# A change to a kernel

A Trainium2 kernel in Tile for eight cores. Each change is traced through the code before it is run; then its result is given, and at the end why.

## The inputs

From the reference program:

~~~python
D_MODEL = 1024
BATCH = 1
SEQ = 256
DEPTH = 2
CTX_LEN = 256
GRID_W = 64
ATTN_WIDTH = D_MODEL // 2
RWKV_WIDTH = D_MODEL - ATTN_WIDTH
ATTN_QK_DIM = 64
ATTN_V_DIM = 2 * ATTN_QK_DIM
ATTN_HEADS = ATTN_WIDTH // ATTN_V_DIM
ROPE_THETA = 10000.0
Q_BLOCK = 128
SUBLN_EPS = 1e-5
RWKV_HEAD = 64
RWKV_HEADS = RWKV_WIDTH // RWKV_HEAD
DECAY_LORA = 32
AAA_LORA = 32
MV_LORA = 32
GATE_LORA = 96
LNX_EPS = 64e-5
IN_SIZES = (ATTN_WIDTH, ATTN_WIDTH, ATTN_WIDTH,
            RWKV_WIDTH, RWKV_WIDTH, RWKV_WIDTH,
            2 * DECAY_LORA, 2 * AAA_LORA, GATE_LORA)
N_IN = sum(IN_SIZES)
D_FF = 2816
N_EXPERTS = 8
TOP_K = 2
D_FF_EXPERT = 3584
NORM_EPS = 1e-6
kernel_name = "hybrid_diffattn_rwkv7_moe_dit"
~~~

The reference program's inputs, by name, type and shape, before any split over the cores:

~~~text
x: bfloat16 [1, 256, 1024]
c: bfloat16 [1, 1024]
ctx: bfloat16 [1, 256, 1024]
c_ctx: bfloat16 [1024]
ada_w: bfloat16 [2, 1024, 6144]
ada_b: bfloat16 [2, 6144]
norm1_g: bfloat16 [2, 1024]
norm2_g: bfloat16 [2, 1024]
w_in: bfloat16 [2, 1024, 3296]
w_out: bfloat16 [2, 1024, 1024]
diff_lambda: bfloat16 [2, 4, 64]
subln_g: bfloat16 [2, 128]
rwkv_mu: bfloat16 [2, 3, 2, 512]
rwkv_w0: bfloat16 [2, 2, 512]
rwkv_w2: bfloat16 [2, 2, 32, 512]
rwkv_a0: bfloat16 [2, 2, 512]
rwkv_a2: bfloat16 [2, 2, 32, 512]
rwkv_v0: bfloat16 [1, 512]
rwkv_v1: bfloat16 [1, 512, 32]
rwkv_v2: bfloat16 [1, 32, 512]
rwkv_g2: bfloat16 [2, 96, 512]
rwkv_k_k: bfloat16 [2, 512]
rwkv_k_a: bfloat16 [2, 512]
rwkv_r_k: bfloat16 [2, 512]
lnx_w: bfloat16 [2, 512]
lnx_b: bfloat16 [2, 512]
ffn_w1: bfloat16 [1, 1024, 2816]
ffn_w3: bfloat16 [1, 1024, 2816]
ffn_w2: bfloat16 [1, 2816, 1024]
router_w: bfloat16 [1, 1024, 8]
exp_w1: bfloat16 [1, 8, 1024, 3584]
exp_w3: bfloat16 [1, 8, 1024, 3584]
exp_w2: bfloat16 [1, 8, 3584, 1024]
final_g: bfloat16 [1024]
~~~

## The kernel

This version passes the check below. Parts that the changes do not touch are left out, as marked.

~~~python
import contextlib
import math
import ml_dtypes
import numpy as np
import concourse.bass as bass
from concourse import mybir
BF = mybir.dt.bfloat16
HF = mybir.dt.float16
F32 = mybir.dt.float32
F32R = mybir.dt.float32r
I32 = mybir.dt.int32
A = mybir.AluOpType
F = mybir.ActivationFunctionType
AX = mybir.AxisListType
GROUPS = [list(range(8))]
KAPPA = -math.exp(-0.5)
HEADS8 = ("core_a", "core_b", "hbm")
def input_shard_spec():
    s = HEADS8
    return {
        "rwkv_w0": (None, None, s),
        "rwkv_w2": (None, None, None, s),
        "rwkv_a0": (None, None, s),
        "rwkv_a2": (None, None, None, s),
        "rwkv_v0": (None, s),
        "rwkv_v2": (None, None, s),
        "rwkv_g2": (None, None, s),
        "rwkv_k_k": (None, s),
        "rwkv_k_a": (None, s),
        "rwkv_r_k": (None, s),
        "lnx_w": (None, s),
        "lnx_b": (None, s),
        "ffn_w1": (None, None, s),
        "ffn_w3": (None, None, s),
        "ffn_w2": (None, s, None),
# ... lines 36 to 39 left out
def _tables():
    p = np.arange(128)
    P, Q = np.meshgrid(p, p, indexing="ij")
    chunk = (P // 64) == (Q // 64)
    blk = (P // 16) == (Q // 16)
    lt, le, gt, ge = P < Q, P <= Q, P > Q, P >= Q
    mfull = np.stack([np.stack([lt & chunk, le & chunk]), np.stack([gt & chunk, ge & chunk])])
    m16t = np.stack([lt & blk, gt & blk])
    m16 = np.stack([gt & blk, lt & blk])
    ml = np.stack([gt & chunk & ~blk, lt & chunk & ~blk])
    ident = np.eye(128)
    rot = np.zeros((128, 128))
    for b in range(0, 128, 32):
        for j in range(16):
            rot[b + j + 16, b + j] = -1.0
# ... lines 55 to 69 stand in the diff
    ]
    bft = np.concatenate([c.astype(np.float32) for c in cols], axis=1)
    inv = 10000.0 ** (-np.arange(0, 32, 2, dtype=np.float32) / 32)
    t = np.arange(256)
    row, col = (t // 64).astype(np.float32), (t % 64).astype(np.float32)
# ... lines 75 to 82 stand in the diff
    def __init__(self, tc, ins, outs):
        self.tc, self.nc, self.ins, self.out = tc, tc.nc, ins, outs[0]
        self.n = 0
        self.stack = contextlib.ExitStack()
    def T(self, pool, shape, dt, tag, bufs=None):
        self.n += 1
        key = (getattr(pool, "name", id(pool)), tag)
        kw = {} if bufs is None else {"bufs": bufs}
        return pool.tile(list(shape), dt, name=f"{tag}_{self.n}", tag=tag, **kw)
    def PS(self, tag, shape=(128, 512), dt=F32, bufs=None):
        bufs = {"n0": 3, "n1": 3}.get(tag, bufs)
        return self.T(self.psum, shape, dt, tag, bufs)
    def exchange(self, out, in_, sems=1, **kw):
        tc = self.tc
        with tc.collective(replica_groups=GROUPS, shared_outs=[out], sems=1) as cc:
            (s,) = cc.sems
            inc = cc.remote_dma_broadcast_einops(out, in_, remote_sem=s, **kw)
            cc.wait_inc(s, inc, acquire=[out])
    def gather(self, out, in_):
        self.exchange(out, in_, repeat="R p f -> S p R f")
    def a2a(self, out, in_):
        self.exchange(out, in_, rearrange="R P S F -> S P R F")
    def newton(self, pool, src, rows, n, scale, eps, floor=None):
# ... lines 106 to 111 left out
        if floor is None:
            v.tensor_scalar(out=X, in0=src, scalar1=scale, scalar2=eps, op0=A.mult, op1=A.add)
        else:
            v.tensor_scalar(out=X, in0=src, scalar1=scale, scalar2=floor, op0=A.mult, op1=A.max)
# ... lines 116 to 122 left out
    def rsqrt_bcast(self, pool, stat_mms, ntok, ncol, scale, eps, floor=None, tag="n0"):
        nc = self.nc
        st = self.PS(tag)
        for j in range(ncol):
            pairs = stat_mms(j)
            for i, (l, r) in enumerate(pairs):
                nc.tensor.matmul(st[:ntok, j : j + 1], lhsT=l, rhs=r, start=i == 0, stop=i == len(pairs) - 1)
        y = self.newton(pool, st[:ntok, 0:ncol], ntok, ncol, scale, eps, floor)
        dg = self.T(pool, [128, ncol, ntok], F32R, f"dg{ncol}_{ntok}", 1)
        for j in range(ncol):
            nc.vector.tensor_scalar(out=dg[:ntok, j, :], in0=self.idf[:ntok, 0:ntok], scalar1=y[:ntok, j : j + 1], scalar2=None, op0=A.mult)
        b = self.PS(tag)
        nc.tensor.matmul(b[:, 0 : ncol * ntok], lhsT=self.onesr[:ntok, :], rhs=dg[:ntok].rearrange("p a b -> p (a b)"), start=True, stop=True)
        return b
    def run(self):
        tc = self.tc
        with tc.sbuf_pool(name="per", bufs=1) as per:
            self.per = per
            with tc.psum_pool(name="ps", bufs=2) as psum:
                self.psum = psum
                with tc.sbuf_pool(name="ffn", bufs=1) as self.ffnp:
                    with tc.sbuf_pool(name="l0", bufs=1) as self.wp:
                        adap = tc.sbuf_pool(name="adap", bufs=1, side="right")
                        self.adap = adap.__enter__()
                        with tc.sbuf_pool(name="emb", bufs=1) as self.emb:
                            self.setup()
                        def between():
                            self.setup2()
                            adap.__exit__(None, None, None)
                            self.wl1 = self.enter(tc.sbuf_pool(name="wl1", bufs=1, side="right"))
                            self.load_layer1()
                        with tc.sbuf_pool(name="m0", bufs=1) as pool:
                            rcv, na = self.mixer(0, pool, between)
                            self.wout(0, pool, rcv, na)
                    self.ewp = self.enter(tc.sbuf_pool(name="ewp", bufs=1, side="right"))
                    self.expert_prefetch()
                    self.layer0()
                self.layer1()
            self.moe()
            self.combine()
# ... lines 163 to 170 stand in the diff
        pid = nc.sync.partition_id()
# ... lines 172 to 258 stand in the diff
        mu = ph[:, 0:12].rearrange("p (j a) -> p j a", a=2)
        v.tensor_tensor(out=der[:, 0:6], in0=mu[:, :, 0], in1=mu[:, :, 1], op=A.add)
        v.tensor_scalar(out=der[:, 0:6], in0=der[:, 0:6], scalar1=-1.0, scalar2=1.0, op0=A.mult, op1=A.add)
        v.tensor_scalar(out=der[:, 6:10], in0=pc[:, 58:62], scalar1=0.5, scalar2=None, op0=A.mult)
        v.tensor_scalar(out=der[:, 10:12], in0=ph[:, 14:16], scalar1=0.5, scalar2=None, op0=A.mult)
        v.tensor_scalar(out=der[:, 12:14], in0=ph[:, 14:16], scalar1=-0.5, scalar2=1.0, op0=A.mult, op1=A.add)
        v.tensor_scalar(out=der[:, 14:15], in0=ph[:, 18:19], scalar1=0.5, scalar2=None, op0=A.mult)
        li = [0.8 - 0.6 * math.exp(-0.3 * l) for l in range(2)]
        for l in range(2):
            v.tensor_scalar(out=der[:, 16 + l : 17 + l], in0=pc[:, 56 + l : 57 + l], scalar1=1.0 - li[l], scalar2=None, op0=A.mult)
# ... lines 269 to 278 stand in the diff
        nlam = T(per, [128, 2], F32, "nlam")
        lsv = ls[:].rearrange("p (l a) -> p l a", a=2)
        v.tensor_tensor(out=nlam[:], in0=lsv[:, :, 1], in1=lsv[:, :, 0], op=A.subtract)
# ... lines 282 to 321 stand in the diff
        mv = pc[:, 62:70].rearrange("p (a q) -> p a q", a=2)
        dv = T(self.adap, [128, 4, 96], HF, "dv")
        c0v = T(self.adap, [128, 4], F32, "c0v")
        v.tensor_tensor(out=c0v[:], in0=mv[:, 0, :], in1=mv[:, 1, :], op=A.add)
        v.tensor_scalar(out=c0v[:], in0=c0v[:], scalar1=-1.0, scalar2=1.0, op0=A.mult, op1=A.add)
        for j, co in enumerate((c0v[:], mv[:, 0, :], mv[:, 1, :])):
            nc.gpsimd.tensor_tensor(out=dv[:, :, 32 * j : 32 * j + 32], in0=v1[:], in1=co.unsqueeze(2).to_broadcast([128, 4, 32]), op=A.mult)
        wvt = T(self.adap, [128, 4, 128], BF, "wvt")
        tp = self.PS("pj", (128, 512), BF)
        for q in range(4):
            nc.tensor.transpose(tp[:, q * 128 : q * 128 + 128], wvr[:, q * 128 : q * 128 + 128], self.idb)
        nc.scalar.copy(out=wvt[:].rearrange("p q n -> p (q n)"), in_=tp[:])
        ep = self.PS("pj")
        for q in range(4):
            nc.tensor.matmul(ep[:, 0:96], lhsT=wvt[:, q, :], rhs=dv[:, q, :], start=q == 0, stop=q == 3)
        nc.scalar.copy(out=pay2[:, 20:68].bitcast(HF), in_=ep[:, 0:96])
        self.gather(rc2[:], pay2[:])
        for j in range(4):
            v.tensor_tensor(
                out=M[:, 0, 2:6].rearrange("p t k s -> p (t k) s").rearrange("p (r j) s -> p r j s", j=4)[:, :, j, :],
                in0=rc2[:, :, 2 * j : 2 * j + 2],
                in1=ab[:, 16:48].rearrange("p (r j) -> p r j", j=4)[:, :, j].unsqueeze(2).to_broadcast([128, 8, 2]),
                op=A.add,
            )
        for j in range(6):
            v.tensor_tensor(
                out=M[:, 1].rearrange("p t k s -> p (t k) s").rearrange("p (r j) s -> p r j s", j=6)[:, :, j, :],
                in0=rc2[:, :, 8 + 2 * j : 10 + 2 * j],
                in1=ab[:, 48:96].rearrange("p (r j) -> p r j", j=6)[:, :, j].unsqueeze(2).to_broadcast([128, 8, 2]),
                op=A.add,
            )
        em = T(self.per, [128, 8, 96], HF, "em")
        nc.gpsimd.tensor_copy(out=em[:], in_=rc2[:, :, 20:68].bitcast(HF))
        self.em = em
        self.coef(0, 1)
# ... lines 357 to 363 stand in the diff
    def expert_prefetch(self):
        self.ew = [self.ins[f"exp_w{i}"][0, 0] for i in (1, 3, 2)]
        self.ew1 = []
        self.msnd = self.T(self.ewp, [128, 8, 8, 32], BF, "msnd")
        for f in range(5):
            w = self.T(self.ewp, [128, 8, 512], BF, f"ew1_{f}")
            self.load(w[:], self.ew[0].rearrange("(k p) n -> p k n", p=128)[:, :, f * 512 : f * 512 + 512])
            self.ew1.append(w)
    def coef(self, l, which):
        nc = self.nc
        M, g = self.M, (self.g1, self.g2)[which]
        a = self.T(self.per, [128, 8, 2], F32, f"coef{l}{which}")
        nc.vector.tensor_scalar(out=a[:], in0=M[:, l, 3 * which + 1], scalar1=1.0, scalar2=None, op0=A.add)
        nc.vector.tensor_tensor(out=a[:], in0=a[:], in1=g[:, 8 * l : 8 * l + 8].unsqueeze(2).to_broadcast([128, 8, 2]), op=A.mult)
        self.AB[l, which] = (a, M[:, l, 3 * which])
    def modmm(self, sc, ada, t0, nt, dst):
        nc = self.nc
        ps = self.PS("pj")
        for j in range(nt):
            for k in range(8):
# ... lines 384 to 427 stand in the diff
        junk = T(self.emb, [128, 1024], BF, "junk", 2)
        for i in range(4):
            nc.scalar.activation(out=junk[:], in_=xall[:, i, :], func=F.Square, accum_out=ss[:, i : i + 1])
        rs = self.newton(self.emb, ss[:], 128, 4, 1.0 / 1024, 1e-6)
        xnT = T(self.emb, [128, 8, 512], HF, "xnT")
        for i in range(4):
            xn = T(self.emb, [128, 1024], HF, "xn", 2)
            nc.vector.tensor_scalar(out=xn[:], in0=xall[:, i, :], scalar1=rs[:, i : i + 1], scalar2=None, op0=A.mult)
            tp = self.PS(f"n{i % 2}", (128, 8, 128), HF)
            for k in range(8):
                nc.tensor.transpose(tp[:, k, :], xn[:, k * 128 : k * 128 + 128], self.idh)
            if i % 2:
                nc.vector.tensor_copy(out=xnT[:, :, i * 128 : i * 128 + 128], in_=tp[:])
            else:
# ... lines 442 to 450 stand in the diff
        tp = self.PS("n0", (128, 8, 64), BF)
        for k in range(8):
# ... lines 453 to 458 stand in the diff
        w = self.win[l]
        wt = (lambda k: w[:, k, c0 : c0 + m]) if c0 >= 0 else (lambda k: self.em[:, k, :])
        if halves:
            for s in range(2):
                for k in range(8):
                    nc.tensor.matmul(ps[64 * s : 64 * s + m, 0:256], lhsT=wt(k), rhs=self.h(k, s), start=k == 0, stop=k == 7)
        else:
            for k in range(8):
                nc.tensor.matmul(ps[:m, lo:512], lhsT=wt(k), rhs=self.hall(k) if lo == 0 else self.h(k, 1), start=k == 0, stop=k == 7)
        return ps
    def attn_proj(self, l, st):
        nc, wk, T = self.nc, self.wk, self.T
        v = nc.vector
        ps = self.proj(l, 0, 128)
        if l == 0:
            nc.scalar.copy(out=st["qT"][:, 0:256], in_=ps[0:64, 0:256])
        nc.scalar.copy(out=st["kT"][:, 0:256], in_=ps[64:128, 0:256])
        qk = T(wk, [128, 256], HF, "qk")
        nc.scalar.copy(out=qk[:], in_=ps[:, 256:512])
        rp = self.PS("pj")
        nc.tensor.matmul(rp[:, 0:256], lhsT=self.rotm, rhs=qk[:], start=True, stop=True)
        t1 = T(wk, [128, 256], F32, "rt1")
        t2 = T(wk, [128, 256], F32, "rt2")
        v.tensor_tensor(out=t1[:], in0=ps[:, 256:512], in1=self.cos, op=A.mult)
        v.tensor_tensor(out=t2[:], in0=rp[:, 0:256], in1=self.sin, op=A.mult)
        nc.gpsimd.tensor_tensor(out=st["qT"][:, 256:512], in0=t1[0:64], in1=t2[0:64], op=A.add)
        nc.gpsimd.tensor_tensor(out=st["kT"][:, 256:512], in0=t1[64:128], in1=t2[64:128], op=A.add)
# ... lines 486 to 488 left out
        nc.scalar.copy(out=vT[:], in_=vp[:])
        yield
        tp = self.PS("pj", (128, 512), HF)
        for i in range(4):
            nc.tensor.transpose(tp[:, i * 128 : i * 128 + 128], vT[:, i * 128 : i * 128 + 128], self.idh)
        nc.scalar.copy(out=st["V"][:], in_=tp[:])
        yield
    def attn(self, l, st, s, snd):
        nc, wk, T = self.nc, self.wk, self.T
# ... lines 498 to 500 left out
        for i in range(2):
            qi = 2 * s + i
            sp = self.PS("pj")
            nc.tensor.matmul(sp[:, 0 : nk * 128], lhsT=st["qT"][:, qi * 128 : qi * 128 + 128], rhs=st["kT"][:, 0 : nk * 128], start=True, stop=True)
            mx = T(wk, [128, 1], F32, "amx", 2)
            v.tensor_reduce(out=mx[:], in_=sp[:, 0 : nk * 128], axis=AX.X, op=A.max)
# ... lines 507 to 509 left out
            nc.scalar.activation(out=pr[:, 0 : nk * 128], in_=sp[:, 0 : nk * 128], func=F.Exp, scale=0.125, bias=mx[:], accum_out=sm[:])
            v.reciprocal(out=sm[:], in_=sm[:])
            dg = T(wk, [128, 128], HF, "adg", 2)
            v.tensor_scalar(out=dg[:], in0=self.idf, scalar1=sm[:], scalar2=None, op0=A.mult)
            yield
            tp = self.PS("pj")
# ... lines 516 to 518 left out
            nc.scalar.copy(out=pt[:, 0 : nk * 128], in_=tp[:, 0 : nk * 128])
            yield
            op = self.PS("pj")
            for j in range(nk):
                nc.tensor.matmul(op[:, 0:128], lhsT=st["V"][:, j, :], rhs=pt[:, j * 128 : j * 128 + 128], start=j == 0, stop=j == nk - 1)
            nc.scalar.copy(out=snd[:, 4 * i : 4 * i + 4, off : off + 32], in_=op[:, 0:128].rearrange("p (r t) -> p r t", t=32))
            yield
    def mix(self, ps, rows, l, j, dst, lo=0, hi=512):
        nc, ph, der = self.nc, self.ph, self.der
        c = 6 * l + 2 * j
        nc.scalar.activation(out=dst[:, lo:hi], in_=ps[:rows, lo:hi], func=F.Copy, scale=der[:rows, 3 * l + j : 3 * l + j + 1])
        d3 = dst[:, lo:hi].rearrange("p (s t) -> p s t", t=256)
        p3 = ps[:rows, lo:hi].rearrange("p (s t) -> p s t", t=256)
        nc.vector.scalar_tensor_tensor(out=d3[:, :, 1:256], in0=p3[:, :, 0:255], scalar=ph[:rows, c : c + 1], in1=d3[:, :, 1:256], op0=A.mult, op1=A.add)
        nc.vector.scalar_tensor_tensor(out=d3[:, :, 0:255], in0=p3[:, :, 1:256], scalar=ph[:rows, c + 1 : c + 2], in1=d3[:, :, 0:255], op0=A.mult, op1=A.add)
    def rwkv_prep(self, l, R):
        nc, wk, T = self.nc, self.wk, self.T
        v, ph, der = nc.vector, self.ph, self.der
# ... lines 537 to 539 left out
        def W(tag, dt=F32, rows=128, n=512):
            return T(wk, [rows, n], dt, tag, 1)
        psl = self.proj(l, 448, 128)
        lo = W("lo", HF)
        nc.scalar.activation(out=lo[0:64, :], in_=psl[0:64, :], func=F.Tanh)
        v.tensor_copy(out=lo[64:128, :], in_=psl[64:128, :])
        psk = self.proj(l, 256, 128)
        lp = [self.PS("n0"), self.PS("n1")]
        for j in range(2):
            nc.tensor.matmul(lp[j][:], lhsT=self.lora[l][:, 128 * j : 128 * j + 128], rhs=lo[:], start=True, stop=True)
        sg, tha = W("sg"), W("tha")
        nc.scalar.activation(out=sg[:], in_=lp[0][:], func=F.Tanh, scale=0.5, bias=der[:, 6 + l : 7 + l])
        k = W("k")
        self.mix(psk, 128, l, 1, k)
        nc.scalar.activation(out=tha[:], in_=lp[1][:], func=F.Tanh, scale=0.5, bias=der[:, 8 + l : 9 + l])
        v.tensor_scalar(out=sg[:], in0=sg[:], scalar1=0.5, scalar2=0.5, op0=A.mult, op1=A.add)
        E = W("E")
        v.tensor_tensor_scan(out=E[0:64, :], data0=self.smask[0:64, :], data1=sg[0:64, :], initial=0.0, op0=A.mult, op1=A.add)
        v.tensor_tensor_scan(out=E[64:128, ::-1], data0=self.smask[64:128, ::-1], data1=sg[64:128, ::-1], initial=0.0, op0=A.mult, op1=A.add)
        sq = W("sq", BF)
        nc.scalar.activation(out=sq[:], in_=k[:], func=F.Square, scale=ph[:, 12 + l : 13 + l])
        g.tensor_tensor(out=sg[:], in0=E[:], in1=sg[:], op=A.subtract)
        sB = self.rsqrt_bcast(wk, lambda j: [(sq[:, j * 128 : j * 128 + 128], self.onesb[:, 0:1])], 128, 4, 0.5, None, floor=1e-24)
        e1, e2, e3 = W("e1"), W("e2"), W("e3")
        nc.scalar.activation(out=e3[:], in_=E[:], func=F.Exp, scale=-KAPPA)
        nc.scalar.activation(out=e2[:], in_=E[:], func=F.Exp, scale=KAPPA)
        nc.scalar.activation(out=e1[:], in_=sg[:], func=F.Exp, scale=KAPPA)
# ... lines 567 to 570 left out
        pcb = PC[:].unsqueeze(2).to_broadcast([128, 8, 64])
        dPC = T(wk, [128, 8, 64], F32, "dPC")
        kd, kk = W("kd"), W("kk")
        fa = W("fa")
# ... lines 575 to 577 left out
        bT, kT = W("bT", F32R), W("kT_", F32R)
        bh, kh, ah = W("bh", HF), W("kh", HF), W("ah", HF)
        v.tensor_tensor(out=kT[:], in0=kd[:], in1=e3[:], op=A.mult)
        g.tensor_tensor(out=c64(kh[:]), in0=c64(kT[:]), in1=pcb, op=A.mult)
        v.scalar_tensor_tensor(out=kk[:], in0=k[:], scalar=ph[:, 12 + l : 13 + l], in1=sB[:], op0=A.mult, op1=A.mult)
# ... lines 583 to 585 left out
        nc.scalar.copy(out=q4(ah[:]), in_=AR[:, :, 0, :])
# ... lines 587 to 591 left out
        vv = W("vv", F32, 128, 256)
        self.mix(psv, 128, l, 2, vv, 0, 256)
        if l == 0:
            g.tensor_copy(out=self.vfirst[:], in_=vv[:])
        else:
            pvm = self.proj(l, -1, 96)
            vm = W("vm", HF, 96)
# ... lines 599 to 601 left out
            nc.scalar.copy(out=m3[0:32], in_=p3[0:32])
            nc.scalar.copy(out=m3[32:64, :, 1:256], in_=p3[32:64, :, 0:255])
            nc.scalar.copy(out=m3[64:96, :, 0:255], in_=p3[64:96, :, 1:256])
            vg = self.PS("pj")
            for s in range(2):
                nc.tensor.matmul(vg[64 * s : 64 * s + 64, 0:256], lhsT=self.v2[:], rhs=vm[:, 256 * s : 256 * s + 256], start=True, stop=True)
            sv, dvv = W("sv", F32, 128, 256), W("dvv", F32, 128, 256)
            nc.scalar.activation(out=sv[:], in_=vg[:, 0:256], func=F.Tanh, scale=0.5, bias=der[:, 14:15])
            g.tensor_tensor(out=dvv[:], in0=self.vfirst[:], in1=vv[:], op=A.subtract)
# ... lines 611 to 613 left out
        nc.scalar.copy(out=vb[:], in_=vv[:])
# ... lines 615 to 625 left out
        V = T(wk, [128, 2, 2, 64], HF, "Vt")
# ... lines 627 to 629 left out
        nc.scalar.copy(out=V[:].rearrange("p i s k -> p (i s k)"), in_=tp[:])
# ... lines 631 to 636 left out
    def rwkv_seg(self, l, s, need_y, R):
        nc, wk, T = self.nc, self.wk, self.T
        v = nc.vector
        mm = nc.tensor.matmul
        V, AR = R["V"], R["AR"]
# ... lines 642 to 658 left out
        rb = T(wk, [128, 2, 2, 128], HF, "rb", 2) if need_y else None
# ... lines 660 to 684 left out
        nc.scalar.copy(out=Rt[:, :, :, 0, :].rearrange("p d i k -> p i d k"), in_=tp[:, :, 0:128].rearrange("p i (d k) -> p i d k", d=2))
        nc.scalar.copy(out=BK[:].rearrange("p i b k -> p i (b k)"), in_=tp[:, :, 128:384])
# ... lines 687 to 692 left out
        nc.scalar.copy(out=Rt[:, :, :, 1, :], in_=av[:, 0:256].rearrange("p (d i k) -> p d i k", d=2, i=2))
# ... lines 694 to 724 left out
        M = T(wk, [128, 4, 128], HF, "Mm", 2)
        nc.scalar.copy(out=cat(M), in_=ps[:])
# ... lines 727 to 740 left out
        nc.scalar.copy(out=cat(R2), in_=step(R1, R1)[:])
# ... lines 742 to 746 left out
        WU = T(wk, [128, 2, 2, 2, 64], HF, "WU", 2)
        pw = ps[:].rearrange("p (d i a k) -> p d i a k", d=2, i=2, a=2)
        nc.scalar.copy(out=WU[:, 0].rearrange("p i d k -> p d i k"), in_=pw[:, :, :, 0, :])
# ... lines 750 to 785 left out
        for st in range(4 * s, 4 * s + 4 - last):
# ... lines 787 to 794 left out
        nc.scalar.copy(out=Sc[0:64, b, :], in_=S[0:64, b, :])
        nc.vector.tensor_copy(out=Sc[64:128, b, :], in_=S[64:128, b, :][:, ::-1, :])
    def rwkv_out(self, l, R, snd, off):
        nc, wk, T = self.nc, self.wk, self.T
# ... lines 799 to 804 left out
        V = R["V"]
        for s in segs:
            WU, ak, rb = R["seg", s]
# ... lines 808 to 821 left out
        nc.scalar.copy(out=rk[:], in_=gp[:, 256 : 256 + n])
        ga = T(wk, [128, n, 64], F32, "yga")
        nc.scalar.copy(out=ga[:].rearrange("p q k -> p (q k)"), in_=gp[:, 0 : 64 * n])
# ... lines 825 to 851 left out
        nc.scalar.copy(out=snd[:, :, off : off + 32], in_=tp[:].rearrange("p (r t) -> p r t", t=32))
    def mixer(self, l, pool, between=None):
        nc, T = self.nc, self.T
# ... lines 855 to 858 left out
        st = dict(qT=T(pool, [64, 512], HF, "qT"), kT=T(pool, [64, 512], HF, "kT"), V=T(pool, [128, 4, 128], HF, "Vat"))
        R = {}
# ... lines 861 to 881 left out
    def wout(self, l, pool, rcv, na):
        nc, T = self.nc, self.T
# ... lines 884 to 896 left out
        rb = self.rsqrt_bcast(pool, lambda j: [(sqf[:, j * 128 : j * 128 + 128], self.onesb[:, 0:1])], 128, nb, 1.0 / 128, 1e-5)
# ... lines 898 to 919 left out
    def norm(self, pool, na, a, b, out, tag="n0"):
        nc, T = self.nc, self.T
# ... lines 922 to 926 left out
        rb = self.rsqrt_bcast(pool, lambda j: [(sq[:, k, :], self.onesb[:, 0:1]) for k in range(8)], na, 1, 1.0 / 1024, 1e-6, tag=tag)
# ... lines 928 to 933 left out
    def layer0(self):
        nc, tc, T = self.nc, self.tc, self.T
        with tc.sbuf_pool(name="f0", bufs=1) as pool:
# ... lines 937 to 940 left out
            f1, f3, f2 = self.ffn
            g = T(pool, [128, 3, 512], HF, "fg")
            for f in range(3):
                m = 128 if f < 2 else 96
                pa, pb = self.PS("n0"), self.PS("n1")
# ... lines 946 to 948 left out
                th = T(pool, [128, 512], F32, "fth", 2)
# ... lines 950 to 966 left out
        T = self.T
# ... lines 968 to 978 left out
    def moe(self):
        tc, nc, T = self.tc, self.nc, self.T
        with tc.sbuf_pool(name="moe", bufs=1) as mp, tc.psum_pool(name="mps", bufs=1) as psum:
# ... lines 982 to 1023 left out
            cb = T(mp, [128, 2], F32, "cmb")
# ... lines 1025 to 1040 left out
        nc, T, tc, snd = self.nc, self.T, self.tc, self.snd
# ... lines 1042 to 1061 left out
    def expert_load(self, f):
        T, mp = self.T, self.mp
        a1, a3, a2 = self.ew
# ... lines 1065 to 1074 left out
    def experts(self, ps_, htm, PM, PW, snd):
        nc, T, mp = self.nc, self.T, self.mp
# ... lines 1077 to 1083 left out
        nc.scalar.copy(out=PT[:], in_=tp[:])
# ... lines 1085 to 1092 left out
        for f in range(7):
# ... lines 1094 to 1097 left out
            pa, pb = self.PS("g", bufs=4), self.PS("g", bufs=4)
# ... lines 1099 to 1101 left out
            th = T(mp, [128, 512], F32, "eth", 2)
# ... lines 1103 to 1115 left out
        nc.scalar.copy(out=ys[:, 0:512], in_=y[0][:])
        v.tensor_copy(out=ys[:, 512:1024], in_=y[1][:])
        for k in range(8):
            op = self.PS("g", bufs=4)
            mm(op[:, 0:256], lhsT=ys[:, k * 128 : k * 128 + 128], rhs=PT[:], start=True, stop=True)
            src = op[:, 0:256].rearrange("p (r t) -> p r t", r=8)
# ... lines 1122 to 1125 left out
~~~

## The check

Each version is built for the chip and then run in the instruction-level simulator with its race detector on. The run must end, and the outputs must be finite and agree with the reference within bounds. A version can fail by a data race, a semaphore race, a deadlock, NaN or inf, wrong values, a read of memory that it has not written, or a refusal by the build. The simulator fills memory that was never written with NaN and refuses most reads of bytes that still belong to an earlier tile. Tile gives a tile its slot at its first write; tiles of one tag take their slots in the order in which the code first writes them, while other ready work may be reordered; a deadlock over slots is found when the kernel is built. The race detector takes semaphore waits and drains, with what follows from them, as order. Queue order serves between TensorE's matmuls and transposes, except in the row-tile case below; on another engine it does not order a compute instruction's write after an earlier compute instruction's read, whatever the distance. It also counts as data races, when nothing orders them, two engines on one PSUM bank and 32-partition quadrant, reads included; two matmuls from different row tiles of one tiling mode into one bank and quadrant; and two Pool instructions in which different Q7 cores both read or both write the same 16 partitions, the cores being counted from each operand's start partition. A wait on an engine's compute instruction covers its earlier compute instructions. Most reads of SBUF or PSUM bytes last written under another tensor's name are refused, padding included.

## Change 1, to the kernel above

~~~diff
--- before.py
+++ after.py
@@ -55,15 +55,11 @@
             rot[b + j, b + j + 16] = 1.0
     tri = (P < Q).astype(float)
     iota = np.broadcast_to(np.arange(256), (128, 256))
-    smask = np.ones((128, 512))
-    smask[:64, 0::64] = 0.0
-    smask[64:, 63::64] = 0.0
     cols = [
         mfull.transpose(2, 0, 1, 3).reshape(128, 512),
         m16t.transpose(1, 0, 2).reshape(128, 256),
         m16.transpose(1, 0, 2).reshape(128, 256),
         ml.transpose(1, 0, 2).reshape(128, 256),
-        ident,
         rot,
         tri,
         iota,
@@ -75,8 +71,8 @@
     dims = np.arange(64)
     ang = np.where((dims < 32)[:, None], row[None, :], col[None, :]) * inv[dims % 16][:, None]
     cos, sin = np.cos(ang), np.sin(ang)
-    f32t = np.concatenate([np.tile(cos, (2, 1)), np.tile(sin, (2, 1)), smask, ident, ident[:, :64] + ident[:, 64:]], axis=1)
-    return bft.astype(ml_dtypes.bfloat16), f32t.astype(np.float32)
+    f32t = np.concatenate([np.tile(cos, (2, 1)), np.tile(sin, (2, 1))], axis=1)
+    return bft.astype(ml_dtypes.bfloat16), f32t.astype(np.float32), ident.astype(ml_dtypes.bfloat16)
 def kernel(tc, ins, outs):
     Kernel(tc, ins, outs).run()
 class Kernel:
@@ -163,8 +159,14 @@
             self.stack.close()
     def enter(self, cm):
         return self.stack.enter_context(cm)
-    def load(self, out, in_):
-        self.nc.sync.dma_start(out=out, in_=in_)
+    def load(self, out, in_, after=None):
+        i = self.nc.sync.dma_start(out=out, in_=in_)
+        if after is not None:
+            self.after(i, after)
+        return i
+    def after(self, later, earlier):
+        info = mybir.DependencyInfo(mybir.DependencyClass.Sync, mybir.DependencyReason.DATA)
+        self.tc.add_manual_dep(later.ins, earlier.ins.name, info, reason="paced load")
     def setup(self):
         nc, ins, per, wp = self.nc, self.ins, self.per, self.wp
         T = self.T
@@ -172,87 +174,131 @@
         self.pid = pid
         half = nc.sync.snap(pid // 2)
         self.half = half
-        ra = T(per, [70, 128], BF, "ra")
-        self.load(ra[0:8, :], ins["c"][0].rearrange("(k p) -> k p", p=128))
-        self.load(ra[8:16, :], ins["c_ctx"].rearrange("(k p) -> k p", p=128))
+        g, sd = nc.gpsimd.dma_start, nc.scalar.dma_start
+        bft, f32t, ident = _tables()
+        bfd, f32d, idd = (nc.inline_tensor(x, name=n) for x, n in ((bft, "bft"), (f32t, "f32t"), (ident, "idt")))
+        idt = T(per, [128, 128], BF, "idt")
+        self.idb = idt[:]
+        raA = T(self.emb, [32, 128], BF, "raA")
+        raB = T(self.emb, [38, 128], BF, "raB")
+        rab = T(self.emb, [96, 128], BF, "rab")
+        rb = T(self.emb, [19, 64], BF, "rb")
+        self.load(raA[0:8, :], ins["c"][0].rearrange("(k p) -> k p", p=128))
+        self.load(raA[8:16, :], ins["c_ctx"].rearrange("(k p) -> k p", p=128))
+        self.load(idt[:], idd[:])
+        sd(out=raA[16:32, :], in_=ins["norm1_g"].rearrange("l (k p) -> (l k) p", p=128))
+        sd(out=rab[:], in_=ins["ada_b"].rearrange("l (j p) -> (l j) p", p=128))
+        ada = T(self.adap, [128, 8, 1536], BF, "ada")
+        aw = [ins["ada_w"][l].rearrange("(k p) n -> p k n", p=128) for l in range(2)]
+        self.load(ada[:, :, 0:256], aw[0][:, :, bass.ds(pid * 256, 256)])
         xall = T(self.emb, [128, 4, 1024], BF, "xall")
         self.load(xall[:, 0:2, :], ins["ctx"][0].rearrange("(a p) d -> p a d", p=128))
         self.load(xall[:, 2:4, :], ins["x"][0].rearrange("(a p) d -> p a d", p=128))
-        ada = T(self.adap, [128, 8, 1536], BF, "ada")
-        aw = [ins["ada_w"][l].rearrange("(k p) n -> p k n", p=128) for l in range(2)]
-        self.load(ada[:, :, 0:256], aw[0][:, :, bass.ds(pid * 256, 256)])
-        bft, f32t = _tables()
-        bfd, f32d = nc.inline_tensor(bft, name="bft"), nc.inline_tensor(f32t, name="f32t")
+        sd(out=rb[12:14, :], in_=ins["rwkv_k_k"][:, :])
+        sd(out=rb[14:16, :], in_=ins["rwkv_k_a"][:, :])
+        sd(out=rb[16:18, :], in_=ins["rwkv_r_k"][:, :])
+        sd(out=rb[18:19, :], in_=ins["rwkv_v0"][:, :])
+        self.load(rb[0:12, :], ins["rwkv_mu"].rearrange("l j a n -> (l j a) n")[:, bass.ds(pid * 64, 64)])
+        g(out=raB[26:28, :], in_=ins["rwkv_w0"].rearrange("l d n -> l (d n)"))
+        g(out=raB[28:30, :], in_=ins["rwkv_a0"].rearrange("l d n -> l (d n)"))
+        g(out=raB[0:16, :], in_=ins["norm2_g"].rearrange("l (k p) -> (l k) p", p=128))
+        g(out=raB[16:24, :], in_=ins["final_g"].rearrange("(k p) -> k p", p=128))
+        g(out=raB[24:26, :], in_=ins["subln_g"][:, :])
+        g(out=raB[30:38, :], in_=ins["rwkv_mu"][1, 2].rearrange("a (q p) -> (a q) p", p=128))
+        v = nc.vector
+        onesb = T(per, [128, 128], BF, "onesb")
+        onesr = T(per, [128, 128], F32R, "onesr")
+        idf = T(per, [128, 128], F32, "idf")
+        idh = T(per, [128, 128], HF, "idh")
+        id2 = T(per, [128, 64], F32, "id2")
+        smask = T(per, [128, 512], BF, "smask")
+        v.memset(onesb[:], 1.0)
+        v.tensor_copy(out=onesr[:], in_=onesb[:])
+        v.memset(smask[:], 1.0)
+        v.memset(smask[0:64, 0::64], 0.0)
+        v.memset(smask[64:128, 63::64], 0.0)
+        v.tensor_copy(out=idh[:], in_=idt[:])
+        v.tensor_copy(out=idf[:], in_=idt[:])
+        for d in range(2):
+            v.tensor_copy(out=id2[64 * d : 64 * d + 64, :], in_=idt[64 * d : 64 * d + 64, 64 * d : 64 * d + 64])
+        self.onesr, self.onesb, self.idf, self.idh, self.id2, self.smask = onesr, onesb, idf[:], idh, id2[:], smask
+        pc = T(per, [128, 166], F32, "pc")
+        pa = self.PS("n0", (128, 32), BF)
+        nc.tensor.transpose(pa[:], raA[:], self.idb[0:32, 0:32])
+        v.tensor_copy(out=pc[:, 0:32], in_=pa[:])
+        self.pc = pc
+        self.g1, self.g2, self.gf = pc[:, 16:32], pc[:, 32:48], pc[:, 48:56]
+        sc = T(per, [128, 8, 4], BF, "sc")
+        cc = T(per, [128, 2, 8], F32, "cc")
+        th = T(per, [128, 2, 8], F32, "cth")
+        nc.scalar.activation(out=th[:], in_=pc[:, 0:16].rearrange("p (s k) -> p s k", s=2), func=F.Tanh, scale=0.5)
+        v.tensor_scalar(out=th[:], in0=th[:], scalar1=0.5, scalar2=0.5, op0=A.mult, op1=A.add)
+        for s in range(2):
+            v.tensor_tensor(out=cc[:, s, :], in0=th[:, 1 - s, :], in1=pc[:, 8 - 8 * s : 16 - 8 * s], op=A.mult)
+        ccv = cc[:].rearrange("p s k -> p k s")
+        v.tensor_copy(out=sc[:, :, 0:2], in_=ccv)
+        v.tensor_tensor(out=sc[:, :, 2:4], in0=ccv, in1=sc[:, :, 0:2], op=A.subtract)
+        M = T(per, [128, 2, 6, 8, 2], F32, "M")
+        self.M = M
+        pay1 = T(per, [128, 4], F32, "pay1")
+        rc1 = T(per, [128, 8, 4], F32, "rc1")
+        pay = self.modmm(sc, ada, 0, 2, pay1[:])
+        self.gather(rc1[:], pay1[:])
+        pa = self.PS("n1", (128, 96), BF)
+        nc.tensor.transpose(pa[:], rab[:], self.idb[0:96, 0:96])
+        v.tensor_copy(out=pc[:, 70:166], in_=pa[:])
+        ab = pc[:, 70:166]
+        put = v.tensor_tensor(
+            out=M[:, 0, 0:2].rearrange("p t k s -> p (t k) s"),
+            in0=rc1[:].rearrange("p r (j s) -> p (r j) s", s=2),
+            in1=ab[:, 0:16].unsqueeze(2).to_broadcast([128, 16, 2]),
+            op=A.add,
+        )
+        self.AB = {}
+        self.coef(0, 0)
+        w0, rest = self.load_win(wp, 0, pay, put)
+        xown = T(self.emb, [64, 1024], BF, "xown")
         cb = T(per, [128, bft.shape[1]], BF, "cb")
+        self.load(cb[:], bfd[:], put)
+        self.load_head_small(0)
+        self.load(xown[0:32, :], ins["ctx"][0][bass.ds(pid * 32, 32), :], put)
+        self.load(xown[32:64, :], ins["x"][0][bass.ds(pid * 32, 32), :], put)
+        first = self.embed(xall, xown)
+        rest()
         cf = T(per, [128, f32t.shape[1]], F32, "cf")
-        self.load(cb[:], bfd[:])
-        self.load(cf[:], f32d[:])
-        g = nc.gpsimd.dma_start
-        g(out=ra[16:32, :], in_=ins["norm1_g"].rearrange("l (k p) -> (l k) p", p=128))
-        g(out=ra[32:48, :], in_=ins["norm2_g"].rearrange("l (k p) -> (l k) p", p=128))
-        g(out=ra[48:56, :], in_=ins["final_g"].rearrange("(k p) -> k p", p=128))
-        g(out=ra[56:58, :], in_=ins["subln_g"][:, :])
-        g(out=ra[58:60, :], in_=ins["rwkv_w0"].rearrange("l d n -> l (d n)"))
-        g(out=ra[60:62, :], in_=ins["rwkv_a0"].rearrange("l d n -> l (d n)"))
-        g(out=ra[62:70, :], in_=ins["rwkv_mu"][1, 2].rearrange("a (q p) -> (a q) p", p=128))
-        rab = T(per, [96, 128], BF, "rab")
-        g(out=rab[:], in_=ins["ada_b"].rearrange("l (j p) -> (l j) p", p=128))
-        rb = T(per, [19, 64], BF, "rb")
-        self.load(rb[0:12, :], ins["rwkv_mu"].rearrange("l j a n -> (l j a) n")[:, bass.ds(pid * 64, 64)])
-        g(out=rb[12:14, :], in_=ins["rwkv_k_k"][:, :])
-        g(out=rb[14:16, :], in_=ins["rwkv_k_a"][:, :])
-        g(out=rb[16:18, :], in_=ins["rwkv_r_k"][:, :])
-        g(out=rb[18:19, :], in_=ins["rwkv_v0"][:, :])
-        w0 = self.load_win(wp, 0)
-        xown = T(self.emb, [64, 1024], BF, "xown")
-        self.load(xown[0:32, :], ins["ctx"][0][bass.ds(pid * 32, 32), :])
-        self.load(xown[32:64, :], ins["x"][0][bass.ds(pid * 32, 32), :])
-        self.load_head_small()
-        self.load(ada[:, :, 256:768], aw[0][:, :, bass.ds(pid * 512 + 2048, 512)])
+        self.load(cf[:], f32d[:], first)
+        self.mfull = cb[:, 0:512]
+        self.m16t, self.m16, self.ml = cb[:, 512:768], cb[:, 768:1024], cb[:, 1024:1280]
+        self.rotm, self.trim, self.iota = cb[:, 1280:1408], cb[:, 1408:1536], cb[:, 1536:1792]
+        self.cos, self.sin = cf[:, 0:256], cf[:, 256:512]
+        self.load(ada[:, :, 256:768], aw[0][:, :, bass.ds(pid * 512 + 2048, 512)], first)
+        self.load(ada[:, :, 768:1536], aw[1][:, :, bass.ds(pid * 768, 768)], first)
+        wvr = T(self.adap, [128, 512], BF, "wvr")
+        self.load(wvr[:], ins["w_in"][1][bass.ds(pid * 128, 128), 2560:3072], first)
+        v1 = T(self.adap, [128, 4, 32], BF, "v1")
+        self.load(v1[:], ins["rwkv_v1"][0].rearrange("(q p) n -> p q n", p=128), first)
         wo0 = T(wp, [128, 8, 1024], BF, "wo0")
-        self.load(wo0[:], ins["w_out"][0].rearrange("(k p) n -> p k n", p=128))
+        self.load(wo0[:], ins["w_out"][0].rearrange("(k p) n -> p k n", p=128), first)
         f1 = T(self.ffnp, [128, 8, 352], BF, "f1")
         f3 = T(self.ffnp, [128, 8, 352], BF, "f3")
         f2 = T(self.ffnp, [128, 3, 1024], BF, "f2")
-        self.load(f1[:], ins["ffn_w1"][0].rearrange("(k p) n -> p k n", p=128))
-        self.load(f3[:], ins["ffn_w3"][0].rearrange("(k p) n -> p k n", p=128))
-        self.load(f2[:, 0:2, :], ins["ffn_w2"][0][0:256, :].rearrange("(k p) n -> p k n", p=128))
-        self.load(f2[0:96, 2, :], ins["ffn_w2"][0][256:352, :])
-        self.load(ada[:, :, 768:1536], aw[1][:, :, bass.ds(pid * 768, 768)])
-        wvr = T(self.adap, [128, 512], BF, "wvr")
-        self.load(wvr[:], ins["w_in"][1][bass.ds(pid * 128, 128), 2560:3072])
-        v1 = T(self.adap, [128, 4, 32], BF, "v1")
-        self.load(v1[:], ins["rwkv_v1"][0].rearrange("(q p) n -> p q n", p=128))
+        self.load(f1[:], ins["ffn_w1"][0].rearrange("(k p) n -> p k n", p=128), first)
+        self.load(f3[:], ins["ffn_w3"][0].rearrange("(k p) n -> p k n", p=128), first)
+        self.load(f2[:, 0:2, :], ins["ffn_w2"][0][0:256, :].rearrange("(k p) n -> p k n", p=128), first)
+        self.load(f2[0:96, 2, :], ins["ffn_w2"][0][256:352, :], first)
         self.rwt = T(per, [128, 8, 9], BF, "rwt")
-        self.load(self.rwt[:, :, 0:8], ins["router_w"][0].rearrange("(k p) n -> p k n", p=128))
-        self.load(self.rwt[:, :, 8:9], ins["router_w"][0].rearrange("(k p) n -> p k n", p=128)[:, :, bass.ds(pid, 1)])
+        self.load(self.rwt[:, :, 0:8], ins["router_w"][0].rearrange("(k p) n -> p k n", p=128), first)
+        self.load(self.rwt[:, :, 8:9], ins["router_w"][0].rearrange("(k p) n -> p k n", p=128)[:, :, bass.ds(pid, 1)], first)
         self.win, self.wo, self.ffn = [w0], [wo0], (f1, f3, f2)
-        self.mfull = cb[:, 0:512]
-        self.m16t, self.m16, self.ml = cb[:, 512:768], cb[:, 768:1024], cb[:, 1024:1280]
-        self.idb, self.rotm, self.trim, self.iota = cb[:, 1280:1408], cb[:, 1408:1536], cb[:, 1536:1664], cb[:, 1664:1920]
-        self.cos, self.sin, self.smask, self.idf, self.id2 = cf[:, 0:256], cf[:, 256:512], cf[:, 512:1024], cf[:, 1024:1152], cf[:, 1152:1216]
-        onesr = T(per, [128, 128], F32R, "onesr")
-        idr = T(per, [128, 128], F32R, "idr")
-        onesb = T(per, [128, 128], BF, "onesb")
-        nc.vector.memset(onesb[:], 1.0)
-        nc.vector.tensor_copy(out=onesr[:], in_=onesb[:])
-        nc.vector.tensor_copy(out=idr[:], in_=self.idf)
-        idh = T(per, [128, 128], HF, "idh")
-        nc.vector.tensor_copy(out=idh[:], in_=self.idf)
-        self.idh = idh
-        self.onesr, self.onesb, self.idr = onesr, onesb, idr
-        pa = self.PS("n0", (128, 256), BF)
-        nc.tensor.transpose(pa[:, 0:70], ra[0:70, :], self.idb[0:70, 0:70])
-        nc.tensor.transpose(pa[:, 70:166], rab[0:96, :], self.idb[0:96, 0:96])
+        pa = self.PS("n0", (128, 38), BF)
+        nc.tensor.transpose(pa[:], raB[:], self.idb[0:38, 0:38])
         pb = self.PS("n1", (64, 64), BF)
         nc.tensor.transpose(pb[:, 0:19], rb[0:19, :], self.idb[0:19, 0:19])
-        pc = T(per, [128, 166], F32, "pc")
-        nc.vector.tensor_copy(out=pc[:], in_=pa[:, 0:166])
+        v.tensor_copy(out=pc[:, 32:70], in_=pa[:])
         ph = T(per, [128, 19], F32, "ph")
-        nc.vector.tensor_copy(out=ph[0:64, :], in_=pb[:, 0:19])
-        nc.vector.tensor_copy(out=ph[64:128, :], in_=pb[:, 0:19])
-        self.pc, self.ph = pc, ph
-        self.g1, self.g2, self.gf = pc[:, 16:32], pc[:, 32:48], pc[:, 48:56]
+        nc.scalar.copy(out=ph[0:64, :], in_=pb[:, 0:19])
+        nc.scalar.copy(out=ph[64:128, :], in_=pb[:, 0:19])
+        self.ph = ph
         der = T(per, [128, 32], F32, "der")
         self.der = der
         v = nc.vector
@@ -269,10 +315,16 @@
         rkb = T(per, [128, 2], BF, "rkb")
         v.tensor_copy(out=rkb[:], in_=ph[:, 16:18])
         self.rkb = rkb
+        self.sc, self.ada, self.wvr, self.v1, self.put_ab = sc, ada, wvr, v1, ab
+    def setup2(self):
+        nc, ins, per, wp, T = self.nc, self.ins, self.per, self.wp, self.T
+        v = nc.vector
+        sc, ada, wvr, v1, ab, pc, M = self.sc, self.ada, self.wvr, self.v1, self.put_ab, self.pc, self.M
         dl = T(self.adap, [128, 2, 2, 2, 64], BF, "dl")
+        li = [0.8 - 0.6 * math.exp(-0.3 * l) for l in range(2)]
         nc.gpsimd.dma_start(out=dl[:].rearrange("p l a b n -> p (l a b n)"), in_=ins["diff_lambda"].rearrange("l a n -> (l a n)").unsqueeze(0).to_broadcast([128, 512]))
         dm = T(self.adap, [128, 2, 2, 64], F32, "dm")
-        v.tensor_tensor(out=dm[:].rearrange("p l a n -> p (l a) n"), in0=dl[:, :, :, 0, :].rearrange("p l a n -> p (l a) n"), in1=dl[:, :, :, 1, :].rearrange("p l a n -> p (l a) n"), op=A.mult)
+        nc.gpsimd.tensor_tensor(out=dm[:].rearrange("p l a n -> p (l a) n"), in0=dl[:, :, :, 0, :].rearrange("p l a n -> p (l a) n"), in1=dl[:, :, :, 1, :].rearrange("p l a n -> p (l a) n"), op=A.mult)
         ls = T(self.adap, [128, 4], F32, "ls")
         v.tensor_reduce(out=ls[:], in_=dm[:].rearrange("p l a n -> p (l a) n"), axis=AX.X, op=A.add)
         nc.scalar.activation(out=ls[:], in_=ls[:], func=F.Exp)
@@ -282,40 +334,7 @@
         for l in range(2):
             v.tensor_scalar(out=nlam[:, l : l + 1], in0=nlam[:, l : l + 1], scalar1=-li[l], scalar2=None, op0=A.add)
         self.nlam = nlam
-        sc = T(per, [128, 8, 4], BF, "sc")
-        cc = T(per, [128, 2, 8], F32, "cc")
-        th = T(per, [128, 2, 8], F32, "cth")
-        nc.scalar.activation(out=th[:, 0, :], in_=pc[:, 8:16], func=F.Tanh, scale=0.5)
-        nc.scalar.activation(out=th[:, 1, :], in_=pc[:, 0:8], func=F.Tanh, scale=0.5)
-        v.tensor_scalar(out=th[:], in0=th[:], scalar1=0.5, scalar2=0.5, op0=A.mult, op1=A.add)
-        v.tensor_tensor(out=cc[:, 0, :], in0=th[:, 0, :], in1=pc[:, 8:16], op=A.mult)
-        v.tensor_tensor(out=cc[:, 1, :], in0=th[:, 1, :], in1=pc[:, 0:8], op=A.mult)
-        for s in range(2):
-            v.tensor_copy(out=sc[:, :, s], in_=cc[:, s, :])
-            v.tensor_tensor(out=sc[:, :, 2 + s], in0=cc[:, s, :], in1=sc[:, :, s], op=A.subtract)
-        M = T(per, [128, 2, 6, 8, 2], F32, "M")
-        self.M = M
-        pay1 = T(per, [128, 4], F32, "pay1")
-        rc1 = T(per, [128, 8, 4], F32, "rc1")
-        self.modmm(sc, ada, 0, 2, pay1[:])
-        self.gather(rc1[:], pay1[:])
-        ab = pc[:, 70:166]
-        def put(dst, src, bias, n):
-            v.tensor_tensor(
-                out=dst.rearrange("p t k s -> p (t k) s"),
-                in0=src,
-                in1=bias.unsqueeze(2).to_broadcast([128, n, 2]),
-                op=A.add,
-            )
-        put(M[:, 0, 0:2], rc1[:].rearrange("p r (j s) -> p (r j) s", s=2), ab[:, 0:16], 16)
-        self.AB = {}
-        self.coef(0, 0)
-        self.embed(xall, xown)
-        self.sc, self.ada, self.wvr, self.v1, self.put_ab = sc, ada, wvr, v1, ab
-    def setup2(self):
-        nc, ins, per, wp, T = self.nc, self.ins, self.per, self.wp, self.T
-        v = nc.vector
-        sc, ada, wvr, v1, ab, pc, M = self.sc, self.ada, self.wvr, self.v1, self.put_ab, self.pc, self.M
+        self.load_head_small(1)
         pay2 = T(per, [128, 68], F32, "pay2")
         rc2 = T(self.adap, [128, 8, 68], F32, "rc2")
         self.modmm(sc, ada, 2, 10, pay2[:, 0:20])
@@ -357,7 +376,9 @@
         self.coef(1, 0)
         self.coef(1, 1)
     def load_layer1(self):
-        self.win.append(self.load_win(self.wl1, 1))
+        w, rest = self.load_win(self.wl1, 1)
+        rest()
+        self.win.append(w)
         wo1 = self.T(self.wl1, [128, 8, 1024], BF, "wo1")
         self.load(wo1[:], self.ins["w_out"][1].rearrange("(k p) n -> p k n", p=128))
         self.wo.append(wo1)
@@ -384,44 +405,47 @@
                 nc.tensor.matmul(ps[:, 4 * j : 4 * j + 4], lhsT=ada[:, k, (t0 + j) * 128 : (t0 + j + 1) * 128], rhs=sc[:, k, :], start=k == 0, stop=k == 7)
         st = self.T(self.per, [128, 12, 4], F32, "mst", 2)
         nc.vector.tensor_copy(out=st[:, 0:nt, :].rearrange("p t c -> p (t c)"), in_=ps[:, 0 : 4 * nt])
-        nc.vector.tensor_tensor(out=dst.rearrange("p (t s) -> p t s", s=2), in0=st[:, 0:nt, 0:2], in1=st[:, 0:nt, 2:4], op=A.add)
-    def load_win(self, pool, l):
+        return nc.vector.tensor_tensor(out=dst.rearrange("p (t s) -> p t s", s=2), in0=st[:, 0:nt, 0:2], in1=st[:, 0:nt, 2:4], op=A.add)
+    def load_win(self, pool, l, a1=None, a2=None):
         W = self.ins["w_in"][l].rearrange("(k p) n -> p k n", p=128)
         pid, half = self.pid, self.half
         w = self.T(pool, [128, 8, 800], BF, f"win{l}")
         G = W[:, :, 0:3072].rearrange("p k (g n) -> p k g n", n=512)
-        for dst, g in ((0, 0), (64, 1), (128, 3), (256, 4), (384, 5)):
-            self.load(w[:, :, dst : dst + 64], G[:, :, g, bass.ds(pid * 64, 64)])
-        self.load(w[:, :, 448:672], W[:, :, 3072:3296])
-        self.load(w[:, :, 672:800], W[:, :, bass.ds(half * 128 + 1024, 128)])
-        self.nc.gpsimd.tensor_copy(out=w[:, :, 192:256], in_=w[:, :, 128:192])
-        self.nc.gpsimd.tensor_copy(out=w[:, :, 320:384], in_=w[:, :, 256:320])
-        return w
-    def load_head_small(self):
+        self.load(w[:, :, 448:672], W[:, :, 3072:3296], a1)
+        for dst, g in ((256, 4), (384, 5), (128, 3), (0, 0), (64, 1)):
+            self.load(w[:, :, dst : dst + 64], G[:, :, g, bass.ds(pid * 64, 64)], a1 if g == 4 else a2)
+        self.load(w[:, :, 672:800], W[:, :, bass.ds(half * 128 + 1024, 128)], a2)
+        def rest():
+            self.nc.vector.tensor_copy(out=w[:, :, 320:384], in_=w[:, :, 256:320])
+            self.nc.vector.tensor_copy(out=w[:, :, 192:256], in_=w[:, :, 128:192])
+        return w, rest
+    def load_head_small(self, l):
         nc, ins, per, T = self.nc, self.ins, self.per, self.T
         g = nc.gpsimd.dma_start
-        self.lora, self.gw, self.lnx = [], [], []
-        for l in range(2):
-            t = T(per, [128, 256], BF, f"lora{l}")
-            nc.gpsimd.memset(t[:], 0.0)
-            for d in range(2):
-                g(out=t[32 * d : 32 * d + 32, 64 * d : 64 * d + 64], in_=ins["rwkv_w2"][l, d])
-                g(out=t[64 + 32 * d : 96 + 32 * d, 128 + 64 * d : 192 + 64 * d], in_=ins["rwkv_a2"][l, d])
-            self.lora.append(t)
-            t = T(per, [96, 64], BF, f"gw{l}")
-            g(out=t[:], in_=ins["rwkv_g2"][l])
-            self.gw.append(t)
-            t = T(per, [128, 2, 64], BF, f"lnx{l}")
-            g(out=t[:, 0, :], in_=ins["lnx_w"][l].unsqueeze(0).to_broadcast([128, 64]))
-            g(out=t[:, 1, :], in_=ins["lnx_b"][l].unsqueeze(0).to_broadcast([128, 64]))
-            self.lnx.append(t)
+        if l == 0:
+            self.lora, self.gw, self.lnx = [], [], []
+        t = T(per, [128, 256], BF, f"lora{l}")
+        nc.gpsimd.memset(t[:], 0.0)
+        for d in range(2):
+            g(out=t[32 * d : 32 * d + 32, 64 * d : 64 * d + 64], in_=ins["rwkv_w2"][l, d])
+            g(out=t[64 + 32 * d : 96 + 32 * d, 128 + 64 * d : 192 + 64 * d], in_=ins["rwkv_a2"][l, d])
+        self.lora.append(t)
+        t = T(per, [96, 64], BF, f"gw{l}")
+        g(out=t[:], in_=ins["rwkv_g2"][l])
+        self.gw.append(t)
+        t = T(per, [128, 2, 64], BF, f"lnx{l}")
+        g(out=t[:, 0, :], in_=ins["lnx_w"][l].unsqueeze(0).to_broadcast([128, 64]))
+        g(out=t[:, 1, :], in_=ins["lnx_b"][l].unsqueeze(0).to_broadcast([128, 64]))
+        self.lnx.append(t)
+        if l == 0:
+            self.BD = T(per, [128, 8, 128], HF, "BDb")
+            nc.gpsimd.memset(self.BD[:], 0.0)
+            self.vfirst = T(per, [128, 256], F32, "vfirst")
+            return
         v2 = T(per, [96, 64], BF, "v2")
         for j in range(3):
             g(out=v2[32 * j : 32 * j + 32, :], in_=ins["rwkv_v2"][0])
         self.v2 = v2
-        self.BD = T(per, [128, 8, 128], HF, "BDb")
-        nc.gpsimd.memset(self.BD[:], 0.0)
-        self.vfirst = T(per, [128, 256], F32, "vfirst")
     def embed(self, xall, xown):
         nc, wp, T = self.nc, self.wp, self.T
         ss = T(self.emb, [128, 4], F32, "ss")
@@ -442,9 +466,16 @@
                 nc.scalar.copy(out=xnT[:, :, i * 128 : i * 128 + 128], in_=tp[:])
         hT = T(wp, [128, 8, 2, 256], HF, "hT")
         a, b = self.AB[0, 0]
-        for s in range(2):
-            for k in range(8):
-                nc.vector.tensor_scalar(out=hT[:, k, s, :], in0=xnT[:, k, s * 256 : s * 256 + 256], scalar1=a[:, k, s : s + 1], scalar2=b[:, k, s : s + 1], op0=A.mult, op1=A.add)
+        first = None
+        for k in range(8):
+            for s in range(2):
+                o, i = hT[:, k, s, :], xnT[:, k, s * 256 : s * 256 + 256]
+                a_, b_ = a[:, k, s : s + 1], b[:, k, s : s + 1]
+                if (2 * k + s) % 3 == 1:
+                    nc.scalar.activation(out=o, in_=i, func=F.Identity, scale=a_, bias=b_)
+                else:
+                    x = nc.vector.tensor_scalar(out=o, in0=i, scalar1=a_, scalar2=b_, op0=A.mult, op1=A.add)
+                    first = first or x
         self.h = lambda k, s: hT[:, k, s, :]
         self.hall = lambda k: hT[:, k].rearrange("p s t -> p (s t)")
         X = T(self.per, [128, 8, 64], F32, "X")
@@ -453,6 +484,7 @@
             nc.tensor.transpose(tp[:, k, :], xown[:, k * 128 : k * 128 + 128], self.idb[0:64, 0:64])
         nc.scalar.copy(out=X[:], in_=tp[:])
         self.X = X
+        return first
     def proj(self, l, c0, m, lo=0, halves=False, tag="pj"):
         nc = self.nc
         ps = self.PS(tag)
~~~

### Trace

1. Hunks, in order.
- `_tables`: `smask` and `ident` leave `cols`/`f32t`; `ident` becomes a third table.
- `load` gains `after`; `after` adds a Sync edge.
- `setup`: `ra` splits into `raA` [32,128] and `raB` [38,128]. `rab` and `rb` move to `emb`. `idt`, `idf`, `id2` and a bf16 `smask` are new `per` tiles; `idr` goes. PSUM tags `n0`, `n1`, `pj` get reordered tiles. Conditioning, `modmm`, gather and `put` move earlier, and many loads are paced.
- `setup2` receives the `dl`/`nlam` work, with the product on GpSimd, and `load_head_small(1)`.
- `load_layer1` unpacks a pair; `modmm` returns an instruction; `load_win` defers its duplicate copies to `rest`, now on VectorE.
- `load_head_small` goes per layer; `embed` spreads its affine over ScalarE and VectorE and returns `first`.

2. Do the constant columns still line up? `cols` gives 512, 256, 256, 256 = 1280, then `rot` to 1408, `tri` to 1536, `iota` to 1792. The views read `1280:1408`, `1408:1536`, `1536:1792`, which match. `f32t` is now cos and sin, 256 columns each, and `cf[:, 0:256], cf[:, 256:512]` agree.

3. Are the rebuilt constants equal? Old `id2` had a one at column p mod 64. The new loop copies `idt[0:64, 0:64]` and `idt[64:128, 64:128]`, two 64-wide identities, so the same bytes result in fp32. `smask` is set to 1.0, then columns 0, 64, ..., 448 of partitions 0–63 and 63, 127, ..., 511 of partitions 64–127 become zero: eight each, as before. Zero and one are exact in bf16. The scan `data0=self.smask[64:128, ::-1]` now mixes bf16 with fp32 `sg`. The VectorE page describes fp32 internal compute with conversion on load, and both inputs start in the same quadrant. Nothing illegal appears; the Trainium skill does not state a dtype rule for this scan.

4. Do the transposed parameters land where their readers look? `raA` rows are c 0–7, c_ctx 8–15, norm1 16–31, all written, giving `pc[:, 0:32]`. `raB` rows are norm2 0–15, final 16–23, subln 24–25, w0 26–27, a0 28–29, mu 30–37, all 38 written. Added to 32 these are 32–47, 48–55, 56–57, 58–59, 60–61, 62–69. Readers use `pc[:, 32:48]`, `48:56`, `56 + l`, `58:62`, `62:70`. `rab` fills 70–165, read as `ab`. `rb` gets 0–11 from SP and 12–18 from ACT, all 19 rows. Each address is correct.

5. Is any `pc` column read before its write? `coef(0, 0)` reads `g1`, columns 16–31, written by the first copy. `put` reads `ab[:, 0:16]`, written just above. `der` reads 56–61 after `v.tensor_copy(out=pc[:, 32:70], in_=pa[:])`. `self.g2` is only indexed into the tuple in `coef(0, 0)`, not read by an instruction. Closed.

6. PSUM transposes: element counts 32, 96, 38 and 19. The PSUM page warns that a 2-byte transpose writes pairs and an odd count zeroes the next half-word. For 19 the extra slot is column 19 of `pb`, which is [64,64], and only `0:19` is read. The others are even. Each goes to its own tile, hence its own bank. `raA` uses K=32, another tiling mode from K=128 matmuls, so with those it makes no row-tile pair of one mode; besides, a later tile in that bank must wait for the slot release, which follows the VectorE evacuation of `pa`. `ph` is now filled by two ScalarE copies from `pb`, a tile VectorE does not read. The output start at partition 64 from input partitions 0–63 is the kind of shift already printed in `kT`'s copy from `ps[64:128]`.

7. Conditioning arithmetic: `th[:, 0]` is c and `th[:, 1]` is c_ctx. For s=0 the product uses `th[:, 1]` and `pc[:, 8:16]`; for s=1, `th[:, 0]` and `pc[:, 0:8]`. Stream 0 remains context. `ccv` is [128,8,2]; `sc[:, :, 0:2]` takes its bf16 rounding and `2:4` its residue. `modmm` sums columns 0:2 with 2:4. Values are unchanged.

8. Can the paced loads form a cycle? `pay` comes from `ada[:, :, 0:256]` and `sc`, whose loads carry no `after`. `put` needs the gather of `pay1` and the unpaced `rab`. `load_win` waits on `pay` or `put`; `cb` and `xown` on `put`. `first` is the k=0, s=0 VectorE affine; it needs `xnT`, thus unpaced `xall` and `idh`, plus `coef(0, 0)`. Nothing before `first` reads `cf`, `wo0`, `f1` or the later `ada` columns. `rest` needs only win loads paced by `pay`/`put`. Every named predecessor is traced before its load, and code order is one valid order for the SP queue.

   Slots: `n0` takes `raA`, then embed tiles 0 and 2, then X, then `raB`; `n1` takes `rab`, embed 1 and 3, then `pb`. Each has a consumer traced before the next code that needs it, with three slots. X needs `xown`, which waits only for `put`. No cycle.

9. Does the edge call have the arguments the right way round? `add_manual_dep(later.ins, earlier.ins.name, ...)` puts the dependent first. These edges only pace; the data dependences are tracked from accesses, so correctness of values does not hang on them. `first = first or x`: index 0 gives 0 % 3 = 0, a VectorE instruction, so `first` is never None.

10. Affine split: indices 1, 4, 7, 10, 13 go to ScalarE, `F.Identity` with `scale=a_, bias=b_`, both [128,1] fp32. The ScalarE page gives `func(scale * in + bias)` with per-partition pointers, and lists identity as filler in every set. Index 15 is 15 % 3 = 0, VectorE. All 16 (k, s) blocks are written.

11. `load_win`: destinations 0, 64, 128, 256, 384, 448–671, 672–799, and copies 192 and 320. The full 800 columns are covered and source groups 0, 1, 3, 4, 5 keep their places. Both callers run `rest()`, after tracing the source loads.

12. Moved definitions. `lora[1]`, `gw[1]`, `lnx[1]` and `v2` now arrive in `setup2`; printed use of `v2` is in the `else` of `if l == 0`. Lists are created at l=0, then appended in order. `BD` and `vfirst` are made at l=0. `nlam` moves to `setup2`; its readers, and the place where `mixer` calls `between`, are left out. `run` does call `wout` after `mixer(0, pool, between)`, and `li` is redefined in `setup2`. `self.idr` disappears; no printed line reads it, and left-out lines cannot be judged.

13. The GpSimd product: `dl` and `dm` are SBUF, partitions 0–127, elementwise, so each Q7 core stays on its own partitions. The consumer `tensor_reduce` is cross-engine and Tile tracks it. `put_ab` is the same `pc` view.

14. Space: `per` loses 256 + 256 + 128 + 512 + 256 + 2816 = 4224 bytes per partition and gains 256 + 512 + 256 + 1024 = 2048. `emb` gains 256 × 3 + 128 = 896. The common sum falls. `emb` tiles are last read inside `setup`, before their pool closes.

15. Weighing: every traced index, operand and dependency closes. The riskiest new access is the read of `pc` in three separately filled ranges, closed by `v.tensor_copy(out=pc[:, 32:70], in_=pa[:])` preceding `der`. The residual risks are a left-out reader of `idr` or an early `nlam` reader (build refusal) and the bf16 scan operand. The forecast is that this version passes.

Verdict before the run: it passes the check (chance of passing: 83 in 100).

### Result

The version passed the check.

## Why change 1 passed

A near version produced NaN or inf:

~~~text
concourse.bass_interp.WorkerFailure: Worker process crashed during simulation: 1 (exit code 1), 2 (exit code 1), 3 (exit code 1), 4 (exit code 1), 5 (exit code 1), 6 (exit code 1), 7 (exit code 1), 8 (exit code 1)
Worker 1 raised bass_rust.NonfiniteError: n0_50_313 has 65536 nan elements, 100%
(The other workers' errors are in this exception's `raised`, and on stderr.)
~~~

From that version to this one:

~~~diff
--- before.py
+++ after.py
@@ -262,10 +262,10 @@
         self.load(cb[:], bfd[:], put)
         self.load_head_small(0)
+        self.load(xown[0:32, :], ins["ctx"][0][bass.ds(pid * 32, 32), :], put)
+        self.load(xown[32:64, :], ins["x"][0][bass.ds(pid * 32, 32), :], put)
         first = self.embed(xall, xown)
         rest()
         cf = T(per, [128, f32t.shape[1]], F32, "cf")
         self.load(cf[:], f32d[:], first)
-        self.load(xown[0:32, :], ins["ctx"][0][bass.ds(pid * 32, 32), :], first)
-        self.load(xown[32:64, :], ins["x"][0][bass.ds(pid * 32, 32), :], first)
         self.mfull = cb[:, 0:512]
         self.m16t, self.m16, self.ml = cb[:, 512:768], cb[:, 768:1024], cb[:, 1024:1280]
~~~

The riskiest spot is the residual input `xown`. `embed(xall, xown)` transposes it into `tp = self.PS("n0", (128, 8, 64), BF)` and copies that to `X`. Tile takes dependences from accesses in the order the code makes them, so a load is the producer of a read only if it is written before it. Here both `self.load(xown[...], ..., put)` calls stand before `first = self.embed(xall, xown)`. Their pacing instruction, `put`, also already exists and needs nothing from `xown`.

The near version placed both loads after `embed`, paced by `first`, which `embed` itself returns. The transposes then had no earlier writer, and the loads could only follow as later writes. The simulator fills unwritten memory with NaN; its message names an `n0` tile, 65536 elements, 100% NaN. 128 × 8 × 64 = 65536, which is the `X` transpose tile. The message does not name `xown`, and a default (128, 512) `n0` tile has the same count, but `T` numbers the tiles as it makes them: the printed `n0` tiles before this one hold 4096 or 131072 elements, and by the printed calls every later `n0` tile has a number above 50. The rule comes from the described behaviour of Tile and the simulator, with the order printed in the code. On a chip the transposes would read whatever bytes were there; not run.

The other new order also holds: `load` adds Sync edges only to instructions already traced.

The trace in hindsight. The forecast was right. Step 8 decided it: "X needs `xown`, which waits only for `put`", and `put` is traced earlier. It asked only about a cycle there; it did not ask whether the `xown` loads precede the transposes, the point on which the near version failed. Step 15 named `pc` as the riskiest access instead. The space sums recount to 4224, 2048 and 896 bytes. Step 12 rested on left-out lines for readers of `idr` and `nlam`; step 3 left the bf16 scan operand open. The pass settles those doubts for the check; it shows nothing about the chip.

To carry over. When loads are delayed behind a pacing instruction, check that each load still stands in the code before the first read of the part of the tile that it fills, especially when the pacing instruction is returned by the function that reads it.
